# Traces of eight batched 2176 × 2176 matrix products

A Trainium2 kernel in Tile, and a series of changes to it. Each change is traced through the code, then its result is given.

For each of 8 batches the kernel sums the elementwise product of the transpose of `a[n]` with `b[n]`, which equals the trace of the product. `gp` loads rows of `a` and `b` as bf16 into `five`, `a_six` and `b_six`; `pe` transposes `a` in 26 tiles per batch through three PSUM `slots`, and the scalar and vector engines copy the tiles into `at`. For batches 0 to 6 `dve` multiplies and sums `at` with `five` and `b_six` into `sums`; for the last batch `b` arrives in nine pieces, shared between `dve` and matmuls accumulated in `trace_ps`. Hand-written semaphores order the work inside one critical section: `moved` opens loaded rows to `pe`, `made` and `free` pass the slots, `product` frees `five` and `b_six`, and `d_late` covers the pieces. `sp` stores the eight sums and a closing wait on `stored` holds the end.

## The reference

~~~python
import numpy as np
def setup_inputs():
    B, N = 8, 2176
    return {
        "a": np.random.randn(B, N, N).astype(np.float32),
        "b": np.random.randn(B, N, N).astype(np.float32),
    }
def reference(a, b):
    prod = np.matmul(a, b)
    traces = np.diagonal(prod, axis1=1, axis2=2).sum(axis=-1)
    return traces.astype(np.float32)
import numpy as _np_drawn
_drawn = setup_inputs
def setup_inputs():
    _np_drawn.random.seed(228853995)
    return _drawn()
~~~

## The kernel

This version passes the check below.

~~~python
from contextlib import ExitStack
import concourse.bass as bass
import concourse.tile as tile
from concourse import mybir
from concourse._compat import with_exitstack
class Counted:
    def __init__(self, nc, name):
        self.sem, self.count = nc.alloc_semaphore(name), 0
    def by(self, ins, n=1):
        ins.then_inc(self.sem, n)
        self.count += n
        return self.count
@with_exitstack
def kernel_body(
    ctx: ExitStack,
    tc: tile.TileContext,
    a: bass.AP,
    b: bass.AP,
    out: bass.AP,
):
    nc = tc.nc
    P = 128
    BATCH, N, N2 = a.shape
    assert N == N2 and N % P == 0
    NT = N // P
    SIX, FIVE = 6, 5
    TWICE = 2 * SIX
    assert TWICE + FIVE == NT
    LAST = BATCH - 1
    bf16 = mybir.dt.bfloat16
    f32 = mybir.dt.float32
    MUL, ADD = mybir.AluOpType.mult, mybir.AluOpType.add
    SLOTS = 3
    HALF = 8 * P
    const = ctx.enter_context(tc.tile_pool(name="const", bufs=1))
    big = ctx.enter_context(tc.tile_pool(name="big", bufs=1))
    psum = ctx.enter_context(tc.tile_pool(name="psum", bufs=1, space=bass.MemoryType.PSUM))
    at = big.tile([P, NT, N], bf16, tag="at")
    a_six = big.tile([P, TWICE, N], bf16, tag="a_six")
    b_six = big.tile([P, TWICE, N], bf16, tag="b_six")
    five = big.tile([P, FIVE, N], bf16, tag="five")
    identity32 = const.tile([P, P], f32, tag="identity32")
    identity16 = const.tile([P, P], bf16, tag="identity16")
    ones = const.tile([P, 1], f32, tag="ones")
    sums = const.tile([P, 2 * LAST], f32, tag="sums")
    late = const.tile([P, 8], f32, tag="late")
    diagonal = const.tile([P, P], bf16, tag="diagonal")
    result = const.tile([P, BATCH], f32, tag="result")
    slots = [psum.tile([P, 8, P], f32, tag=f"aT{k}", name=f"aT{k}") for k in range(SLOTS)]
    trace_ps = psum.tile([P, P], f32, tag="trace")
    total = psum.tile([1, 2 * LAST + 1], f32, tag="total")
    groups = [(0, SIX), (SIX * P, SIX), (TWICE * P, FIVE)]
    def tiles_of(rows, start, m):
        words = rows.bitcast(f32)
        dst = at[:, :, start:start + P * m].rearrange("q v (p r) -> q v p r", r=m)
        pairs, singles = [], []
        for first, bm in groups:
            v = first // P
            if bm % 2 == 0:
                for t in range(bm // 2):
                    pairs.append((v + 2 * t, first // 2 + t, bm // 2))
            else:
                singles += [(v + r, first + r, bm) for r in range(bm)]
        for v, c0, step in pairs:
            yield (
                [(f32, r, words[:, r, c0:c0 + step * (P - 1) + 1:step]) for r in range(m)],
                dst[:, v:v + 2, :, :],
                lambda ps: ps[:, 0:m, :].bitcast(bf16).rearrange("q r (p s) -> q s p r", s=2),
            )
        each = 16 // m
        for at0 in range(0, len(singles), each):
            some = singles[at0:at0 + each]
            yield (
                [
                    (bf16, n * m + r, rows[:, r, c0:c0 + step * (P - 1) + 1:step])
                    for n, (_, c0, step) in enumerate(some) for r in range(m)
                ],
                dst[:, some[0][0]:some[0][0] + len(some), :, :],
                lambda ps, k=len(some): ps.bitcast(bf16).rearrange("q a b -> q (a b)")[
                    :, 0:k * m * P
                ].rearrange("q (n r p) -> q n p r", r=m, p=P),
            )
    six_tiles = [
        t for g in range(2)
        for t in tiles_of(a_six[:, g * SIX:(g + 1) * SIX, :], g * SIX * P, SIX)
    ]
    five_tiles = list(tiles_of(five, TWICE * P, FIVE))
    tiles = five_tiles + six_tiles
    EACH, HEAD = len(tiles), len(five_tiles)
    SECOND = HEAD + len(six_tiles) // 2
    on_vector = [n for n in range(EACH) if n % 4 == 3]
    on_scalar = [n for n in range(EACH) if n % 4 != 3]
    def flat(t):
        return t.rearrange("p r k -> p (r k)")
    def six(src):
        return src[0:TWICE * P, :].rearrange("(g p r) k -> p g (r k)", g=2, r=SIX)
    def rows_of(src, start, m, r0, r1):
        return src[start:start + P * m, :].rearrange("(p r) k -> p (r k)", r=m)[:, r0 * N:r1 * N]
    by_twos = "p (g r) k -> p g (r k)"
    def last_b(v):
        if v < TWICE:
            return b_six[:, v, :]
        return five[:, v - TWICE, :]
    class Piece:
        def __init__(self, v0, v1, lo=0, hi=N, parts=((0, P),)):
            self.v0, self.v1, self.lo, self.hi, self.parts = v0, v1, lo, hi, parts
            t, base = (b_six, 0) if v0 < TWICE else (five, TWICE)
            start, m = next((s, m) for s, m in groups if s <= v0 * P < s + m * P)
            r0, r1 = v0 - start // P, v1 - start // P
            assert r1 <= m and (v1 - v0 == 1 or (lo, hi) == (0, N))
            self.dst = flat(t[:, v0 - base:v1 - base, :])[:, lo:hi + (v1 - v0 - 1) * N]
            src = b[LAST, start:start + P * m, :].rearrange("(p r) k -> p (r k)", r=m)
            self.src = src[:, r0 * N + lo:(r1 - 1) * N + hi]
    pieces = [
        Piece(0, 6), Piece(6, 10), Piece(10, 12), Piece(12, 14), Piece(14, 15, parts=((0, 8), (8, 120), (120, P))),
        Piece(15, 16),
        Piece(16, 17, 6 * P, N), Piece(16, 17, 2 * P, 6 * P), Piece(16, 17, 0, 2 * P),
    ]
    shares = [
        (0, N, 0), (0, N, 0), (0, 0, 7), (0, 0, 6), (0, N, 0), (HALF, N, 2),
        (6 * P, 11 * P, 0), (0, 0, 0), (0, 0, 0),
    ]
    words, middle = flat(b_six[:, 0:2, :].bitcast(f32)), N // 2
    nc.scalar.dma_start(out=words, in_=rows_of(a[0], TWICE * P, FIVE, 0, 1))
    nc.scalar.copy(out=five[:, 0, :middle], in_=words[:, :middle])
    nc.vector.tensor_copy(out=five[:, 0, middle:], in_=words[:, middle:])
    with tc.tile_critical(no_gpsimd_drain=True) as section:
        def counted(name):
            return Counted(nc, name)
        d_a6, d_a5, d_b6, d_b5 = (counted(f"load_{x}") for x in ("a6", "a5", "b6", "b5"))
        d_half = [counted(f"half{g}") for g in range(2)]
        d_late = [counted(f"late{n}") for n in range(len(pieces))]
        zeros, ready = counted("zeros"), counted("ready")
        moved, made = nc.alloc_semaphore("moved"), nc.alloc_semaphore("made")
        free = [nc.alloc_semaphore(f"free{k}") for k in range(SLOTS)]
        scalar_done, vector_done = counted("scalar_done"), counted("vector_done")
        product, early, added = counted("product"), counted("early"), counted("added")
        parts, summed, resulted = counted("parts"), counted("summed"), counted("resulted")
        stored, idle = counted("stored"), nc.alloc_semaphore("idle")
        gp = nc.gpsimd
        arrivals = []
        def fetch(count, dst, src, opens=0):
            reached = count.by(gp.dma_start(out=dst, in_=src), 16)
            if opens:
                arrivals.append((count.sem, reached, opens))
        for n in range(BATCH):
            if n == 0:
                fetch(d_a5, flat(five[:, 1:FIVE, :]), rows_of(a[0], TWICE * P, FIVE, 1, FIVE), 1)
            else:
                gp.wait_ge(product.sem, 2 * n - 1)
                fetch(d_a5, flat(five), rows_of(a[n], TWICE * P, FIVE, 0, FIVE), 1)
                gp.wait_ge(made, EACH * n)
            if n < LAST:
                fetch(d_a6, a_six.rearrange(by_twos, g=2), six(a[n]), 2)
            else:
                for g in range(2):
                    fetch(
                        d_half[g], flat(a_six[:, g * SIX:(g + 1) * SIX, :]),
                        rows_of(a[n], g * SIX * P, SIX, 0, SIX), 1,
                    )
            if n == 0:
                tc.wait_critical_data_deps()
                gp.wait_ge(zeros.sem, 2)
                for t in (identity32, identity16):
                    ready.by(gp.affine_select(
                        out=t, in_=t, compare_op=mybir.AluOpType.not_equal, fill=1.0, base=0,
                        pattern=[[-1, P]], channel_multiplier=1,
                    ))
            if n < LAST:
                gp.wait_ge(made, EACH * n + HEAD)
                fetch(d_b5, flat(five), rows_of(b[n], TWICE * P, FIVE, 0, FIVE))
                if n:
                    gp.wait_ge(product.sem, 2 * n)
                fetch(d_b6, b_six.rearrange(by_twos, g=2), six(b[n]))
                continue
            gp.wait_ge(product.sem, 2 * n)
            for k, piece in enumerate(pieces):
                if piece.v0 == TWICE:
                    gp.wait_ge(made, EACH * n + HEAD)
                for p0, p1 in piece.parts:
                    fetch(d_late[k], piece.dst[p0:p1], piece.src[p0:p1])
        for _ in range(20):
            gp.sem_inc(idle)
        gp.drain()
        sp = nc.sync
        for sem, reached, opens in arrivals:
            sp.wait_ge(sem, reached)
            sp.sem_inc(moved, opens)
        pe = nc.tensor
        pe.wait_ge(ready.sem, 3)
        for k in range(SLOTS):
            pe.sem_inc(free[k])
        with pe.Fori(0, BATCH):
            for n, (moves, _, _) in enumerate(tiles):
                if n in (0, HEAD, SECOND):
                    pe.wait_ge(moved, 1).then_inc(moved, -1)
                ps = slots[n % SLOTS]
                pe.wait_ge(free[n % SLOTS], 1).then_inc(free[n % SLOTS], -1)
                for dtype, place, src in moves:
                    if dtype == f32:
                        last = pe.transpose(ps[:, place, :], src, identity32)
                    else:
                        ps16 = ps.bitcast(bf16).rearrange("q a b -> q (a b)")
                        last = pe.transpose(ps16[:, place * P:(place + 1) * P], src, identity16)
                last.then_inc(made, 1)
        pe.wait_ge(product.sem, 2 * LAST)
        early.by(pe.matmul(total[:, 0:2 * LAST], ones, sums, start=True, stop=True))
        pe.wait_ge(scalar_done.sem, BATCH)
        pe.wait_ge(vector_done.sem, BATCH)
        work = []
        for k, (piece, (lo, hi, more)) in enumerate(zip(pieces, shares)):
            mine = []
            for v in range(piece.v0, piece.v1):
                row = last_b(v)
                for c in range(piece.lo, piece.hi, P):
                    if not lo <= c < hi:
                        mine.append((k, at[:, v, c:c + P], row[:, c:c + P]))
            work += mine
            if more:
                x = at[:, piece.v1 - 1, :]
                work += [(k, x[:, 0:P], x[:, 0:4 * P])] * more
        waited, real = -1, [w for w in work if w[2].shape[-1] == P]
        for w in work:
            k, x, y = w
            if k != waited:
                pe.wait_ge(d_late[k].sem, d_late[k].count)
                waited = k
            if y.shape[-1] == P:
                ins = pe.matmul(trace_ps, x, y, start=w is real[0], stop=w is real[-1])
            else:
                pe.matmul(slots[0][:, 0:4, :], x, y, start=True, stop=True)
        added.by(ins)
        act = nc.scalar
        for n in range(BATCH):
            for t in on_scalar:
                _, dst, view = tiles[t]
                if t == on_scalar[0] and n:
                    act.wait_ge(product.sem, 2 * n)
                act.wait_ge(made, EACH * n + t + 1)
                ins = act.copy(out=dst, in_=view(slots[t % SLOTS]))
                if t != on_scalar[-1]:
                    ins.then_inc(free[t % SLOTS], 1)
                else:
                    scalar_done.by(ins)
        dve = nc.vector
        ready.by(dve.memset(ones, 1.0))
        for t in (identity32, identity16):
            zeros.by(dve.memset(t, 0.0))
        def multiply_reduce(x, y, acc, out=None):
            return dve.tensor_tensor_reduce(
                out=x if out is None else out, in0=x, in1=y, scale=1.0, scalar=0.0,
                op0=MUL, op1=ADD, accum_out=acc,
            )
        for n in range(BATCH):
            for t in on_vector:
                _, dst, view = tiles[t]
                if t == on_vector[0] and n:
                    dve.wait_ge(product.sem, 2 * n)
                dve.wait_ge(made, EACH * n + t + 1)
                ins = dve.tensor_copy(out=dst, in_=view(slots[t % SLOTS]))
                if t != on_vector[-1]:
                    ins.then_inc(free[t % SLOTS], 1)
                else:
                    vector_done.by(ins)
            dve.wait_ge(vector_done.sem, n + 1).then_inc(free[on_vector[-1] % SLOTS], 1)
            dve.wait_ge(scalar_done.sem, n + 1).then_inc(free[on_scalar[-1] % SLOTS], 1)
            if n == LAST:
                continue
            for k, (load, t, v0) in enumerate(((d_b5, five, TWICE), (d_b6, b_six, 0))):
                dve.wait_ge(load.sem, 16 * (n + 1))
                product.by(multiply_reduce(
                    flat(at[:, v0:v0 + t.shape[1], :]), flat(t), sums[:, 2 * n + k:2 * n + k + 1],
                ))
        dve.wait_ge(early.sem, 1)
        dve.reduce_sum(
            out=result[:1, 0:LAST],
            in_=total[:, 0:2 * LAST].rearrange("o (b n) -> o b n", n=2),
            axis=mybir.AxisListType.X,
        )
        cols = 0
        for k, (piece, (lo, hi, _)) in enumerate(zip(pieces, shares)):
            if hi > lo:
                dve.wait_ge(d_late[k].sem, d_late[k].count)
                t, base = (b_six, 0) if piece.v0 < TWICE else (five, TWICE)
                if piece.v1 - piece.v0 > 1:
                    x = flat(at[:, piece.v0:piece.v1, :])
                    y = flat(t[:, piece.v0 - base:piece.v1 - base, :])
                else:
                    x, y = at[:, piece.v0, lo:hi], last_b(piece.v0)[:, lo:hi]
                parts.by(multiply_reduce(x, y, late[:, cols:cols + 1]))
                cols += 1
        dve.wait_ge(added.sem, 1)
        parts.by(multiply_reduce(identity32, trace_ps, late[:, cols:cols + 1], out=diagonal))
        cols += 1
        for c in range(cols):
            pe.wait_ge(parts.sem, c + 1)
            ins = pe.matmul(
                total[:, 2 * LAST:], ones, late[:, c:c + 1], start=c == 0, stop=c == cols - 1,
            )
        summed.by(ins)
        dve.wait_ge(summed.sem, 1)
        resulted.by(dve.tensor_copy(out=result[:1, LAST:], in_=total[:, 2 * LAST:]))
        sp.wait_ge(resulted.sem, 1)
        stored.by(sp.dma_start(
            out=out.rearrange("(a b) -> a b", a=1), in_=result[:1, :],
        ), 16)
    landed = gp.to_reg(16)
    awaited = gp.wait_ge(stored.sem, landed).then_inc(stored.sem, 1)
    tc.add_manual_dep(
        awaited.ins, section.name,
        mybir.DependencyInfo(mybir.DependencyClass.NoSync, mybir.DependencyReason.DATA),
    )
_INS = ['a', 'b']
_OUTS = [((8,), 'float32')]
def kernel(**inputs):
    import numpy as _np
    import concourse.bacc as _bacc
    import concourse.tile as _tile
    from concourse import mybir as _mybir
    from concourse.bass_utils import run_bass_kernel_spmd as _run
    nc = _bacc.Bacc("TRN2", target_bir_lowering=False, num_devices=1)
    arrays, args = {}, []
    for name in _INS:
        a = _np.ascontiguousarray(inputs[name])
        if a.dtype.kind in "iu":
            a = a.astype(_np.int64)
        arrays[f"in_{name}_dram"] = a
        args.append(nc.dram_tensor(f"in_{name}_dram", a.shape, _mybir.dt.from_np(a.dtype), kind="ExternalInput").ap())
    for i, (shape, dtype) in enumerate(_OUTS):
        dt = _mybir.dt.from_np(_np.dtype(dtype))
        args.append(nc.dram_tensor(f"out_{i}_dram", shape, dt, kind="ExternalOutput").ap())
    with _tile.TileContext(nc) as tc:
        kernel_body(tc, *args)
    r = _run(nc, [arrays], core_ids=[0])
    got = tuple(r.results[0][f"out_{i}_dram"] for i in range(len(_OUTS)))
    return got[0]
~~~

## The check

Each version is built for the chip and then run in the instruction-level simulator with its race detector on. The run must end, and the outputs must be finite and agree with the reference within bounds. A version can fail by a data race (a PSUM bank conflict among them), a semaphore race, a deadlock, NaN or inf, wrong values, a read of memory that it has not written, or a refusal by the build. The simulator fills memory that was never written with NaN and refuses most reads of bytes that still belong to an earlier tile. Tile gives a tile its slot at its first write; tiles of one tag take their slots in the order in which the code first writes them, while other ready work may be reordered; a deadlock over slots is found when the kernel is built.

## Change 1, to the kernel above

~~~diff
--- before.py
+++ after.py
@@ -304,8 +304,8 @@
         stored.by(sp.dma_start(
             out=out.rearrange("(a b) -> a b", a=1), in_=result[:1, :],
         ), 16)
-    landed = gp.to_reg(16)
-    awaited = gp.wait_ge(stored.sem, landed).then_inc(stored.sem, 1)
+    landed = sp.to_reg(16)
+    awaited = sp.wait_ge(stored.sem, landed).then_inc(stored.sem, 1)
     tc.add_manual_dep(
         awaited.ins, section.name,
         mybir.DependencyInfo(mybir.DependencyClass.NoSync, mybir.DependencyReason.DATA),
~~~

The closing wait on `stored` and the register `landed` it compares against move from the `gp` queue to the `sp` queue, with the manual dependency on `section` kept. Two things are to be checked: whether the wait on `sp` comes after the `dma_start` that raises `stored`, and whether the kernel's end still follows the landing of `out` and the end of the work queued on `gp`.

Inside the section `sp` runs `sp.wait_ge(resulted.sem, 1)` and then the `sp.dma_start` of `result[:1, :]`, which adds 16 to `stored`. The new wait stands after the `with` block, and `tc.add_manual_dep` ties it to `section.name`, so it is placed behind the section and behind that `dma_start` on the same queue. Its own `then_inc` of 1 comes only once it has passed, so the 16 it needs is the transfer's own, complete only when all the data has landed.

On `gp` the section ends with the loads of the nine pieces, twenty `gp.sem_inc(idle)` and `gp.drain()`. `dve` waits for pieces 0, 1, 4, 5 and 6 and `pe` for 2, 3, 5, 6, 7 and 8, all before `resulted` is raised, so every load has landed before the store is issued. The last instructions on `gp` run out by themselves. The drain and barrier at the kernel's tail then join `gp` with `sp`, whose queue gets there only after `out` has landed.

Verdict: it passes the check.

Result: the version passed the check.

## Change 2, on top of change 1

~~~diff
--- before.py
+++ after.py
@@ -48,6 +48,7 @@
     result = const.tile([P, BATCH], f32, tag="result")
     slots = [psum.tile([P, 8, P], f32, tag=f"aT{k}", name=f"aT{k}") for k in range(SLOTS)]
     trace_ps = psum.tile([P, P], f32, tag="trace")
+    near_ps = psum.tile([P // 2, P // 2], f32, tag="near")
     total = psum.tile([1, 2 * LAST + 1], f32, tag="total")
     groups = [(0, SIX), (SIX * P, SIX), (TWICE * P, FIVE)]
     def tiles_of(rows, start, m):
@@ -116,9 +117,10 @@
         Piece(15, 16),
         Piece(16, 17, 6 * P, N), Piece(16, 17, 2 * P, 6 * P), Piece(16, 17, 0, 2 * P),
     ]
+    NEAR = len(pieces) - 2
     shares = [
         (0, N, 0), (0, N, 0), (0, 0, 7), (0, 0, 6), (0, N, 0), (HALF, N, 2),
-        (6 * P, 11 * P, 0), (0, 0, 0), (0, 0, 0),
+        (7 * P, 11 * P, 0), (0, 0, 0), (0, 0, 0),
     ]
     words, middle = flat(b_six[:, 0:2, :].bitcast(f32)), N // 2
     nc.scalar.dma_start(out=words, in_=rows_of(a[0], TWICE * P, FIVE, 0, 1))
@@ -134,7 +136,8 @@
         moved, made = nc.alloc_semaphore("moved"), nc.alloc_semaphore("made")
         free = [nc.alloc_semaphore(f"free{k}") for k in range(SLOTS)]
         scalar_done, vector_done = counted("scalar_done"), counted("vector_done")
-        product, early, added = counted("product"), counted("early"), counted("added")
+        product, early = counted("product"), counted("early")
+        added = [counted(f"added{x}") for x in range(2)]
         parts, summed, resulted = counted("parts"), counted("summed"), counted("resulted")
         stored, idle = counted("stored"), nc.alloc_semaphore("idle")
         gp = nc.gpsimd
@@ -209,27 +212,33 @@
         pe.wait_ge(vector_done.sem, BATCH)
         work = []
         for k, (piece, (lo, hi, more)) in enumerate(zip(pieces, shares)):
-            mine = []
+            wide = P if k < NEAR else P // 2
             for v in range(piece.v0, piece.v1):
                 row = last_b(v)
-                for c in range(piece.lo, piece.hi, P):
+                for c in range(piece.lo, piece.hi, wide):
                     if not lo <= c < hi:
-                        mine.append((k, at[:, v, c:c + P], row[:, c:c + P]))
-            work += mine
+                        acc = trace_ps if k < NEAR else near_ps
+                        work.append((k, acc, at[:, v, c:c + wide], row[:, c:c + wide]))
             if more:
                 x = at[:, piece.v1 - 1, :]
-                work += [(k, x[:, 0:P], x[:, 0:4 * P])] * more
-        waited, real = -1, [w for w in work if w[2].shape[-1] == P]
+                work += [(k, None, x[:, 0:P], x[:, 0:4 * P])] * more
+        waited = -1
+        ends = [
+            (next(w for w in work if w[1] is acc), next(w for w in work[::-1] if w[1] is acc))
+            for acc in (trace_ps, near_ps)
+        ]
         for w in work:
-            k, x, y = w
+            k, acc, x, y = w
             if k != waited:
                 pe.wait_ge(d_late[k].sem, d_late[k].count)
                 waited = k
-            if y.shape[-1] == P:
-                ins = pe.matmul(trace_ps, x, y, start=w is real[0], stop=w is real[-1])
-            else:
+            if acc is None:
                 pe.matmul(slots[0][:, 0:4, :], x, y, start=True, stop=True)
-        added.by(ins)
+                continue
+            first, final = ends[k >= NEAR]
+            ins = pe.matmul(acc, x, y, start=w is first, stop=w is final)
+            if w is final:
+                added[k >= NEAR].by(ins)
         act = nc.scalar
         for n in range(BATCH):
             for t in on_scalar:
@@ -289,13 +298,20 @@
                     x, y = at[:, piece.v0, lo:hi], last_b(piece.v0)[:, lo:hi]
                 parts.by(multiply_reduce(x, y, late[:, cols:cols + 1]))
                 cols += 1
-        dve.wait_ge(added.sem, 1)
-        parts.by(multiply_reduce(identity32, trace_ps, late[:, cols:cols + 1], out=diagonal))
-        cols += 1
+        heights = [P] * cols
+        for done, acc in zip(added, (trace_ps, near_ps)):
+            h = acc.shape[0]
+            dve.wait_ge(done.sem, 1)
+            parts.by(multiply_reduce(
+                identity32[:h, :h], acc, late[:h, cols:cols + 1], out=diagonal[:h, :h],
+            ))
+            heights.append(h)
+            cols += 1
         for c in range(cols):
             pe.wait_ge(parts.sem, c + 1)
             ins = pe.matmul(
-                total[:, 2 * LAST:], ones, late[:, c:c + 1], start=c == 0, stop=c == cols - 1,
+                total[:, 2 * LAST:], ones[:heights[c]], late[:heights[c], c:c + 1],
+                start=c == 0, stop=c == cols - 1,
             )
         summed.by(ins)
         dve.wait_ge(summed.sem, 1)
~~~

The products of the last two pieces become 64-wide blocks accumulated in a new PSUM tile `near_ps` with its own `added` semaphore, and column block 6 of row 16 moves to the tensor engine. Two things are to be checked: whether `slots`, `trace_ps`, `near_ps` and `total` fit together in PSUM's banks, and whether every column of row 16 is counted exactly once.

Each of the three `slots` is `[P, 8, P]` in f32: 8 × 128 × 4 = 4096 bytes per partition, two banks of 2 KiB, so the three take six banks. `trace_ps` needs 512 bytes per partition, `near_ps` 64 × 4 = 256 and `total` 15 × 4 = 60, but a PSUM tile is padded to a whole bank, and each has its own tag in a pool with `bufs=1`. The sum is 6 + 1 + 1 + 1 = 9 banks, 18 KiB. The Trainium skill, page "PSUM — Partial Sum Buffer", gives a partition 8 banks, 16 KiB. The version it starts from filled exactly eight, so the pool no longer fits and the build refuses it.

In row 16, `dve` takes `(7 * P, 11 * P, 0)`, four blocks. `pe` adds block 6 and blocks 11 to 16 into `trace_ps`, seven blocks. Pieces 7 and 8 give twelve 64-wide blocks over columns 0 to `6 * P`, six blocks. 4 + 7 + 6 = 17, each counted once, so the columns are right and the ninth bank alone decides.

Verdict: the build refuses it.

Result: the version was refused by the build.

~~~text
ValueError: Not enough space for pool "psum" with 18 kb per partition, max_allocated=0 in MemoryType.PSUM. There was 8 banks left
  Pool allocated at kernel.py:37
  line 349, in kernel: kernel_body(tc, *args)
~~~

## Change 3, to the kernel above

~~~diff
--- before.py
+++ after.py
@@ -266,7 +266,7 @@
             dve.wait_ge(scalar_done.sem, n + 1).then_inc(free[on_scalar[-1] % SLOTS], 1)
             if n == LAST:
                 continue
-            for k, (load, t, v0) in enumerate(((d_b5, five, TWICE), (d_b6, b_six, 0))):
+            for k, (load, t, v0) in enumerate(((d_b6, b_six, 0), (d_b5, five, TWICE))):
                 dve.wait_ge(load.sem, 16 * (n + 1))
                 product.by(multiply_reduce(
                     flat(at[:, v0:v0 + t.shape[1], :]), flat(t), sums[:, 2 * n + k:2 * n + k + 1],
@@ -280,7 +280,7 @@
         cols = 0
         for k, (piece, (lo, hi, _)) in enumerate(zip(pieces, shares)):
             if hi > lo:
-                dve.wait_ge(d_late[k].sem, d_late[k].count)
+                dve.wait_ge(d_late[k].sem, 16)
                 t, base = (b_six, 0) if piece.v0 < TWICE else (five, TWICE)
                 if piece.v1 - piece.v0 > 1:
                     x = flat(at[:, piece.v0:piece.v1, :])
@@ -304,12 +304,7 @@
         stored.by(sp.dma_start(
             out=out.rearrange("(a b) -> a b", a=1), in_=result[:1, :],
         ), 16)
-    landed = gp.to_reg(16)
-    awaited = gp.wait_ge(stored.sem, landed).then_inc(stored.sem, 1)
-    tc.add_manual_dep(
-        awaited.ins, section.name,
-        mybir.DependencyInfo(mybir.DependencyClass.NoSync, mybir.DependencyReason.DATA),
-    )
+        sp.wait_ge(stored.sem, 16)
 _INS = ['a', 'b']
 _OUTS = [((8,), 'float32')]
 def kernel(**inputs):
~~~

The two products of each batch swap order, the vector engine waits for 16 on every `d_late[k]`, and the wait on `stored` moves into the section on `sp`. Two things are to be checked: whether `product` at `2 * n - 1` means the multiply reading `five` is finished before `five` is refilled, and whether 16 on `d_late[k]` covers every part of the piece `dve` reads.

In the new order `k == 0` is `(d_b6, b_six, 0)`. In batch 0 the multiply reading `b_six` raises `product` to 1, and the one reading `five` raises it to 2. `gp` opens batch 1 with `gp.wait_ge(product.sem, 2 * n - 1)`, which asks for 1, and then `fetch(d_a5, flat(five), ...)` overwrites all of `five` with rows of `a[1]`. The earlier `gp.wait_ge` calls are on `zeros` and on `made` at 8, both met before batch 0 multiplies anything.

So the refill may start once `b_six` has been read, while the multiply of `five` is only next on `dve`. The load writes `five` under that read: a data race, and on a chip rows of `a[1]` could enter the sum of batch 0.

`Piece(14, 15, ...)` is loaded in three `parts`, so `d_late[4].count` is 48 and `dve` reads all 128 partitions. Waiting for 16 there is a second fault, but it belongs to batch 7, and the refill of batch 1 is met first. The `sp` wait follows its own `dma_start` and does no harm.

Verdict: it fails with a data race.

Result: the version failed with a data race.

~~~text
RaceCondition: Single-core race (core 0)
WRITE(five_67) without proper synchronization with prior op READ(five_67) which is DVE instruction #13, but this WRITE is only synchronized with DVE instructions through #12. The current op is SDMA packets on SWDGE queue 0 (qPoolDynamic) engines 0,1,2,3,4,5,6,7,8,9,10,11,12,13,14,15 (#4 on engine 0).
Prior Instruction I-906 : DVE TENSOR_TENSOR_REDUCE wait:S[load_b5]>=16 out=[dt.bfloat16@at_64_set+26112:[[36992, 128], [1, 10880]], dt.float32@sums_71_set+1:[[14, 128], [1, 1]]] in=[dt.bfloat16@at_64_set+26112:[[36992, 128], [1, 10880]], dt.bfloat16@five_67_set:[[10880, 128], [1, 10880]], 0, 1] isa_opcode=174 verify=True op_name=TENSOR_TENSOR_REDUCE rd1_en=True subdim=0 shape=CustomDveShape.TTSS imm2=0.0 row=1 perf_max=0 stateful=False 
[cut]
~~~

## Change 4, on top of change 1

~~~diff
--- before.py
+++ after.py
@@ -44,10 +44,11 @@
     ones = const.tile([P, 1], f32, tag="ones")
     sums = const.tile([P, 2 * LAST], f32, tag="sums")
     late = const.tile([P, 8], f32, tag="late")
-    diagonal = const.tile([P, P], bf16, tag="diagonal")
+    diagonals = [const.tile([h, h], bf16, tag=f"diagonal{h}", name=f"diagonal{h}") for h in (P, P // 2)]
     result = const.tile([P, BATCH], f32, tag="result")
     slots = [psum.tile([P, 8, P], f32, tag=f"aT{k}", name=f"aT{k}") for k in range(SLOTS)]
     trace_ps = psum.tile([P, P], f32, tag="trace")
+    near_ps = slots[1][:P // 2, 0, :P // 2]
     total = psum.tile([1, 2 * LAST + 1], f32, tag="total")
     groups = [(0, SIX), (SIX * P, SIX), (TWICE * P, FIVE)]
     def tiles_of(rows, start, m):
@@ -116,9 +117,10 @@
         Piece(15, 16),
         Piece(16, 17, 6 * P, N), Piece(16, 17, 2 * P, 6 * P), Piece(16, 17, 0, 2 * P),
     ]
+    NEAR = len(pieces) - 2
     shares = [
         (0, N, 0), (0, N, 0), (0, 0, 7), (0, 0, 6), (0, N, 0), (HALF, N, 2),
-        (6 * P, 11 * P, 0), (0, 0, 0), (0, 0, 0),
+        (7 * P, 11 * P, 0), (0, 0, 0), (0, 0, 0),
     ]
     words, middle = flat(b_six[:, 0:2, :].bitcast(f32)), N // 2
     nc.scalar.dma_start(out=words, in_=rows_of(a[0], TWICE * P, FIVE, 0, 1))
@@ -134,7 +136,8 @@
         moved, made = nc.alloc_semaphore("moved"), nc.alloc_semaphore("made")
         free = [nc.alloc_semaphore(f"free{k}") for k in range(SLOTS)]
         scalar_done, vector_done = counted("scalar_done"), counted("vector_done")
-        product, early, added = counted("product"), counted("early"), counted("added")
+        product, early = counted("product"), counted("early")
+        added = [counted(f"added{x}") for x in range(2)]
         parts, summed, resulted = counted("parts"), counted("summed"), counted("resulted")
         stored, idle = counted("stored"), nc.alloc_semaphore("idle")
         gp = nc.gpsimd
@@ -209,27 +212,33 @@
         pe.wait_ge(vector_done.sem, BATCH)
         work = []
         for k, (piece, (lo, hi, more)) in enumerate(zip(pieces, shares)):
-            mine = []
+            wide = P if k < NEAR else P // 2
             for v in range(piece.v0, piece.v1):
                 row = last_b(v)
-                for c in range(piece.lo, piece.hi, P):
+                for c in range(piece.lo, piece.hi, wide):
                     if not lo <= c < hi:
-                        mine.append((k, at[:, v, c:c + P], row[:, c:c + P]))
-            work += mine
+                        acc = trace_ps if k < NEAR else near_ps
+                        work.append((k, acc, at[:, v, c:c + wide], row[:, c:c + wide]))
             if more:
                 x = at[:, piece.v1 - 1, :]
-                work += [(k, x[:, 0:P], x[:, 0:4 * P])] * more
-        waited, real = -1, [w for w in work if w[2].shape[-1] == P]
+                work += [(k, None, x[:, 0:P], x[:, 0:4 * P])] * more
+        waited = -1
+        ends = [
+            (next(w for w in work if w[1] is acc), next(w for w in work[::-1] if w[1] is acc))
+            for acc in (trace_ps, near_ps)
+        ]
         for w in work:
-            k, x, y = w
+            k, acc, x, y = w
             if k != waited:
                 pe.wait_ge(d_late[k].sem, d_late[k].count)
                 waited = k
-            if y.shape[-1] == P:
-                ins = pe.matmul(trace_ps, x, y, start=w is real[0], stop=w is real[-1])
-            else:
+            if acc is None:
                 pe.matmul(slots[0][:, 0:4, :], x, y, start=True, stop=True)
-        added.by(ins)
+                continue
+            first, final = ends[k >= NEAR]
+            ins = pe.matmul(acc, x, y, start=w is first, stop=w is final)
+            if w is final:
+                added[k >= NEAR].by(ins)
         act = nc.scalar
         for n in range(BATCH):
             for t in on_scalar:
@@ -289,13 +298,20 @@
                     x, y = at[:, piece.v0, lo:hi], last_b(piece.v0)[:, lo:hi]
                 parts.by(multiply_reduce(x, y, late[:, cols:cols + 1]))
                 cols += 1
-        dve.wait_ge(added.sem, 1)
-        parts.by(multiply_reduce(identity32, trace_ps, late[:, cols:cols + 1], out=diagonal))
-        cols += 1
+        heights = [P] * cols
+        for done, acc, diagonal in zip(added, (trace_ps, near_ps), diagonals):
+            h = acc.shape[0]
+            dve.wait_ge(done.sem, 1)
+            parts.by(multiply_reduce(
+                identity32[:h, :h], acc, late[:h, cols:cols + 1], out=diagonal[:h, :h],
+            ))
+            heights.append(h)
+            cols += 1
         for c in range(cols):
             pe.wait_ge(parts.sem, c + 1)
             ins = pe.matmul(
-                total[:, 2 * LAST:], ones, late[:, c:c + 1], start=c == 0, stop=c == cols - 1,
+                total[:, 2 * LAST:], ones[:heights[c]], late[:heights[c], c:c + 1],
+                start=c == 0, stop=c == cols - 1,
             )
         summed.by(ins)
         dve.wait_ge(summed.sem, 1)
~~~

The last two pieces are accumulated as 64-wide blocks in `near_ps`, a view of `slots[1]`, with a second `added` semaphore, a second `diagonals` tile and column block 6 moved to the tensor engine. Two things are to be checked: whether the last transposes in `slots[1]` are copied out before `near_ps` is written, and whether the final matmuls read only written rows of `late`.

`EACH` is 8 + 18 = 26, and `slots[1]` takes the tiles with `n % 3 == 1`, the last being 25. Since 25 % 4 is 1, tile 25 is `on_scalar[-1]`, and its copy raises `scalar_done` once per batch. `pe.wait_ge(scalar_done.sem, BATCH)` asks for 8 before any entry of `work`, so the copy of batch 7 is complete before a matmul writes `near_ps`. Tile 22, the one before in that slot, was released through `free[1]`. The fillers write `slots[0]` and `trace_ps` has its own bank, so the starting matmul of `near_ps` clears written bits of neither.

`dve` reduces pieces 0, 1, 4, 5 and 6 into columns 0 to 4 of `late`, then `trace_ps` into column 5, all over 128 rows. The reduction over `near_ps` waits for `added[1]` and writes `late[:64, 6:7]`. `heights` is six times 128 and then 64, so the last matmul reads `ones[:64]` and `late[:64, 6:7]`. Each waits for `parts` at `c + 1`, so only written rows are read.

Verdict: it passes the check.

Result: the version passed the check.

## Change 5, on top of change 4

~~~diff
--- before.py
+++ after.py
@@ -49,7 +49,7 @@
     slots = [psum.tile([P, 8, P], f32, tag=f"aT{k}", name=f"aT{k}") for k in range(SLOTS)]
     trace_ps = psum.tile([P, P], f32, tag="trace")
     near_ps = slots[1][:P // 2, 0, :P // 2]
-    total = psum.tile([1, 2 * LAST + 1], f32, tag="total")
+    total = psum.tile([1, 2 * LAST + 8], f32, tag="total")
     groups = [(0, SIX), (SIX * P, SIX), (TWICE * P, FIVE)]
     def tiles_of(rows, start, m):
         words = rows.bitcast(f32)
@@ -190,7 +190,7 @@
             sp.wait_ge(sem, reached)
             sp.sem_inc(moved, opens)
         pe = nc.tensor
-        pe.wait_ge(ready.sem, 3)
+        pe.wait_ge(ready.sem, 4)
         for k in range(SLOTS):
             pe.sem_inc(free[k])
         with pe.Fori(0, BATCH):
@@ -253,6 +253,7 @@
                     scalar_done.by(ins)
         dve = nc.vector
         ready.by(dve.memset(ones, 1.0))
+        ready.by(dve.memset(late, 0.0))
         for t in (identity32, identity16):
             zeros.by(dve.memset(t, 0.0))
         def multiply_reduce(x, y, acc, out=None):
@@ -275,7 +276,7 @@
             dve.wait_ge(scalar_done.sem, n + 1).then_inc(free[on_scalar[-1] % SLOTS], 1)
             if n == LAST:
                 continue
-            for k, (load, t, v0) in enumerate(((d_b5, five, TWICE), (d_b6, b_six, 0))):
+            for k, (load, t, v0) in enumerate(((d_b6, b_six, 0), (d_b5, five, TWICE))):
                 dve.wait_ge(load.sem, 16 * (n + 1))
                 product.by(multiply_reduce(
                     flat(at[:, v0:v0 + t.shape[1], :]), flat(t), sums[:, 2 * n + k:2 * n + k + 1],
@@ -289,7 +290,7 @@
         cols = 0
         for k, (piece, (lo, hi, _)) in enumerate(zip(pieces, shares)):
             if hi > lo:
-                dve.wait_ge(d_late[k].sem, d_late[k].count)
+                dve.wait_ge(d_late[k].sem, 16)
                 t, base = (b_six, 0) if piece.v0 < TWICE else (five, TWICE)
                 if piece.v1 - piece.v0 > 1:
                     x = flat(at[:, piece.v0:piece.v1, :])
@@ -298,30 +299,24 @@
                     x, y = at[:, piece.v0, lo:hi], last_b(piece.v0)[:, lo:hi]
                 parts.by(multiply_reduce(x, y, late[:, cols:cols + 1]))
                 cols += 1
-        heights = [P] * cols
         for done, acc, diagonal in zip(added, (trace_ps, near_ps), diagonals):
             h = acc.shape[0]
             dve.wait_ge(done.sem, 1)
             parts.by(multiply_reduce(
-                identity32[:h, :h], acc, late[:h, cols:cols + 1], out=diagonal[:h, :h],
+                identity32[:h, :h], acc, late[:h, cols:cols + 1], out=diagonal,
             ))
-            heights.append(h)
             cols += 1
-        for c in range(cols):
-            pe.wait_ge(parts.sem, c + 1)
-            ins = pe.matmul(
-                total[:, 2 * LAST:], ones[:heights[c]], late[:heights[c], c:c + 1],
-                start=c == 0, stop=c == cols - 1,
-            )
-        summed.by(ins)
+        tail = total[:, 2 * LAST:2 * LAST + cols]
+        pe.wait_ge(parts.sem, cols)
+        summed.by(pe.matmul(tail, ones, late[:, 0:cols], start=True, stop=True))
         dve.wait_ge(summed.sem, 1)
-        resulted.by(dve.tensor_copy(out=result[:1, LAST:], in_=total[:, 2 * LAST:]))
+        resulted.by(dve.reduce_sum(out=result[:1, LAST:], in_=tail, axis=mybir.AxisListType.X))
         sp.wait_ge(resulted.sem, 1)
         stored.by(sp.dma_start(
             out=out.rearrange("(a b) -> a b", a=1), in_=result[:1, :],
         ), 16)
-    landed = sp.to_reg(16)
-    awaited = sp.wait_ge(stored.sem, landed).then_inc(stored.sem, 1)
+    landed = act.to_reg(16)
+    awaited = act.wait_ge(stored.sem, landed).then_inc(stored.sem, 1)
     tc.add_manual_dep(
         awaited.ins, section.name,
         mybir.DependencyInfo(mybir.DependencyClass.NoSync, mybir.DependencyReason.DATA),
~~~

The batch products swap order, `dve` waits for 16 on each `d_late[k]`, a zeroed `late` is summed by one matmul and a reduction, and the closing wait moves to `act`. Two things are to be checked: whether `product` at `2 * n - 1` means `five` has been read before its refill, and whether 16 on `d_late[k]` covers every part of the piece `dve` reads.

With `(d_b6, b_six, 0)` first, batch 0 brings `product` to 1 when `b_six` has been read and to 2 when `five` has been read. `gp` enters batch 1 through `gp.wait_ge(product.sem, 2 * n - 1)`, a wait for 1, and then issues `fetch(d_a5, flat(five), ...)`, which writes every byte of `five`. At that count `dve` has finished only the `b_six` multiply; the multiply of `at[:, 12:17, :]` with the rows of `b[0]` in `five` follows it. The load is ordered behind the first multiply and not behind the second, so it writes `five` while `dve` still has to read it. That is a data race, and on a chip batch 0 could get a wrong sum.

The load of piece 4 is three `fetch` calls, so its count is 48, and `dve` takes all its columns on 128 partitions. A wait for 16 covers a third of that count. This second fault stands in batch 7, long after the refill of batch 1, which is met first. The zeroed `late`, the wider `total` and the `act` wait play no part in it.

Verdict: it fails with a data race.

Result: the version failed with a data race.

~~~text
RaceCondition: Single-core race (core 0)
WRITE(five_67) without proper synchronization with prior op READ(five_67) which is DVE instruction #14, but this WRITE is only synchronized with DVE instructions through #13. The current op is SDMA packets on SWDGE queue 0 (qPoolDynamic) engines 0,1,2,3,4,5,6,7,8,9,10,11,12,13,14,15 (#4 on engine 0).
Prior Instruction I-915 : DVE TENSOR_TENSOR_REDUCE wait:S[load_b5]>=16 out=[dt.bfloat16@at_64_set+26112:[[36992, 128], [1, 10880]], dt.float32@sums_71_set+1:[[14, 128], [1, 1]]] in=[dt.bfloat16@at_64_set+26112:[[36992, 128], [1, 10880]], dt.bfloat16@five_67_set:[[10880, 128], [1, 10880]], 0, 1] isa_opcode=174 verify=True op_name=TENSOR_TENSOR_REDUCE rd1_en=True subdim=0 shape=CustomDveShape.TTSS imm2=0.0 row=1 perf_max=0 stateful=False 
[cut]
~~~

## Change 6, to the kernel above

~~~diff
--- before.py
+++ after.py
@@ -223,7 +223,7 @@
         for w in work:
             k, x, y = w
             if k != waited:
-                pe.wait_ge(d_late[k].sem, d_late[k].count)
+                pe.wait_ge(d_late[k].sem, 16)
                 waited = k
             if y.shape[-1] == P:
                 ins = pe.matmul(trace_ps, x, y, start=w is real[0], stop=w is real[-1])
~~~

The tensor engine's wait before each piece of the last batch compares `d_late[k]` with 16 in place of its full count. Two things are to be checked: whether every piece with an entry in `work` is loaded by a single `fetch`, and whether `dve` waits for all `parts` of the piece that is loaded by several.

`shares` gives pieces 0, 1 and 4 the entry `(0, N, 0)`: `if not lo <= c < hi` rejects every column and `more` is 0, so they put nothing into `work`. Pieces 2 and 3 give all their columns, piece 5 columns 0 to `8 * P`, piece 6 those from `11 * P`, and pieces 7 and 8 all of theirs. For these six `parts` is the default `((0, P),)`, one `fetch` each, and `count.by(..., 16)` leaves the count at 16. A transfer issued from `gp` reaches 16 only when all 16 DMA engines have posted, each after its own data. So 16 is the full count of every piece `pe` waits for.

`Piece(14, 15, ...)` is piece 4, loaded for partitions 0 to 8, 8 to 120 and 120 to 128, so `d_late[4].count` is 48. Its reader is `dve`, through `at[:, 14, :]` and `five[:, 2, :]`, and `dve.wait_ge(d_late[k].sem, d_late[k].count)` is untouched and asks for 48. All three parts have landed before that read.

Verdict: it passes the check.

Result: the version passed the check.

## Change 7, on top of change 4

~~~diff
--- before.py
+++ after.py
@@ -44,11 +44,11 @@
     ones = const.tile([P, 1], f32, tag="ones")
     sums = const.tile([P, 2 * LAST], f32, tag="sums")
     late = const.tile([P, 8], f32, tag="late")
-    diagonals = [const.tile([h, h], bf16, tag=f"diagonal{h}", name=f"diagonal{h}") for h in (P, P // 2)]
+    diagonal = const.tile([P, P], bf16, tag="diagonal")
     result = const.tile([P, BATCH], f32, tag="result")
     slots = [psum.tile([P, 8, P], f32, tag=f"aT{k}", name=f"aT{k}") for k in range(SLOTS)]
     trace_ps = psum.tile([P, P], f32, tag="trace")
-    near_ps = slots[1][:P // 2, 0, :P // 2]
+    near_ps = psum.tile([P // 2, P // 2], f32, tag="near")
     total = psum.tile([1, 2 * LAST + 1], f32, tag="total")
     groups = [(0, SIX), (SIX * P, SIX), (TWICE * P, FIVE)]
     def tiles_of(rows, start, m):
@@ -299,11 +299,11 @@
                 parts.by(multiply_reduce(x, y, late[:, cols:cols + 1]))
                 cols += 1
         heights = [P] * cols
-        for done, acc, diagonal in zip(added, (trace_ps, near_ps), diagonals):
+        for done, acc in zip(added, (trace_ps, near_ps)):
             h = acc.shape[0]
             dve.wait_ge(done.sem, 1)
             parts.by(multiply_reduce(
-                identity32[:h, :h], acc, late[:h, cols:cols + 1], out=diagonal[:h, :h],
+                identity32[:h, :h], acc, late[:h, cols:cols + 1], out=diagonal,
             ))
             heights.append(h)
             cols += 1
~~~

`near_ps` becomes a PSUM tile of its own in place of a view of `slots[1]`, and both diagonal reductions write one whole `[P, P]` tile `diagonal`. Two things are to be checked: whether `slots`, `trace_ps`, `near_ps` and `total` fit together in PSUM's banks, and whether the output `diagonal` matches the shape of `identity32[:h, :h]` and `acc` in both reductions.

The three `slots` take 4096 bytes per partition each, six banks of 2 KiB. `trace_ps`, `near_ps` and `total` are padded to one bank each, which makes nine against the eight that PSUM has. This is a fault that would refuse the build. A tile is symbolic at its `psum.tile(...)` call, though, and gets memory only afterwards, while an instruction's operands are compared as its call runs in `kernel_body`.

`diagonal` is now one `[P, P]` tile, passed whole as `out`. In the first pass `acc` is `trace_ps`, `h` is 128, and `identity32[:h, :h]`, `acc` and `diagonal` all have 128 partitions. In the second pass `acc` is `near_ps`, `h` is 64, so `identity32[:64, :64]` and `acc` have 64 partitions and `late[:64, cols:cols + 1]` has 64, but `out=diagonal` has 128. An elementwise reduction takes one number of partitions for all its operands, so `dve.tensor_tensor_reduce` refuses the second call. It is reached while the body is still being traced, before the nine banks are laid out.

Verdict: the build refuses it.

Result: the version was refused by the build.

~~~text
AssertionError: custom_op TENSOR_TENSOR_REDUCE: partition size mismatch: AP[0] has 128 partitions, AP[1] has 64 partitions
  line 349, in kernel: kernel_body(tc, *args)
  line 305, in kernel_body: parts.by(multiply_reduce(
  line 259, in multiply_reduce: return dve.tensor_tensor_reduce(
~~~

## Change 8, on top of change 6

~~~diff
--- before.py
+++ after.py
@@ -192,7 +192,7 @@
             pe.sem_inc(free[k])
         with pe.Fori(0, BATCH):
             for n, (moves, _, _) in enumerate(tiles):
-                if n in (0, HEAD, SECOND):
+                if n in (0, HEAD):
                     pe.wait_ge(moved, 1).then_inc(moved, -1)
                 ps = slots[n % SLOTS]
                 pe.wait_ge(free[n % SLOTS], 1).then_inc(free[n % SLOTS], -1)
~~~

The tensor engine no longer takes a count from `moved` at tile `SECOND`, so it takes two per batch. Two things are to be checked: whether the counts `sp` adds to `moved` in a batch are all taken in that batch, so that each wait stands for its own load, and whether `d_half[1]` has landed before the last batch's tiles from `SECOND` on are transposed.

In batch 0 `sp` adds 1 to `moved` when `d_a5` arrives and 2 when `d_a6` arrives, three in all. `pe` now takes one at tile 0 and one at `HEAD`, which is 8, so one count is left over. In batch 1 the wait at tile 0 asks for 1 and passes on that leftover. The other wait there, on `free[0]`, is met by the copy of tile 24 of batch 0.

Meanwhile `gp` loads rows of `b[0]` into `five` once `made` reaches 8, and refills it with `a[1]` only after `product` reaches 1. Tile 0 of batch 1 transposes out of `five`, and nothing it has waited for covers either load. `pe` reads `five` while the `d_b5` load may still be writing it: a data race, and on a chip rows of `b` could be transposed as `a`.

In batch 7 the tiles from `SECOND`, 17, read the half of `a_six` that `d_half[1]` fills. By then `pe` has taken 16 counts of the 24 added, so this half is not awaited either. That second fault comes six batches later.

Verdict: it fails with a data race.

Result: the version failed with a data race.

~~~text
RaceCondition: Single-core race (core 0)
READ(five_67) without proper synchronization with prior op WRITE(five_67) that updates load_b5 to 16, but this READ only waited on load_b5 >= 0. The prior op is SDMA packets on SWDGE queue 0 (qPoolDynamic) engines 0,1,2,3,4,5,6,7,8,9,10,11,12,13,14,15 (#2 on engine 0).
Prior Instruction I-96 :  PL DMACopy wait:S[made]>=8 out=[dt.bfloat16@five_67_set:[[10880, 128], [1, 10880]]] in=[dt.float32@in_b_dram_set+3342336:[[10880, 128], [1, 10880]]] queue=qPoolDynamic mode=Copy oob_is_err=True cce_op=AluOpType.bypass single_packet=False ant_dge_precooked=False  update:S[load_b5]+=16
[cut]
~~~

## Change 9, to the kernel above

~~~diff
--- before.py
+++ after.py
@@ -280,7 +280,7 @@
         cols = 0
         for k, (piece, (lo, hi, _)) in enumerate(zip(pieces, shares)):
             if hi > lo:
-                dve.wait_ge(d_late[k].sem, d_late[k].count)
+                dve.wait_ge(d_late[k].sem, 16)
                 t, base = (b_six, 0) if piece.v0 < TWICE else (five, TWICE)
                 if piece.v1 - piece.v0 > 1:
                     x = flat(at[:, piece.v0:piece.v1, :])
@@ -304,12 +304,7 @@
         stored.by(sp.dma_start(
             out=out.rearrange("(a b) -> a b", a=1), in_=result[:1, :],
         ), 16)
-    landed = gp.to_reg(16)
-    awaited = gp.wait_ge(stored.sem, landed).then_inc(stored.sem, 1)
-    tc.add_manual_dep(
-        awaited.ins, section.name,
-        mybir.DependencyInfo(mybir.DependencyClass.NoSync, mybir.DependencyReason.DATA),
-    )
+        sp.wait_ge(stored.sem, 16)
 _INS = ['a', 'b']
 _OUTS = [((8,), 'float32')]
 def kernel(**inputs):
~~~

The vector engine waits for 16 on each `d_late[k]` in place of its full count, and the closing wait on `stored` moves from `gp` after the section to `sp` inside it. Two things are to be checked: whether 16 on `d_late[k]` covers every part of the piece `dve` reads, and whether the wait on `sp` holds the kernel's end until `out` has landed.

`Piece(14, 15, ...)` has `parts=((0, 8), (8, 120), (120, P))`, so `gp` issues three `fetch` calls on `d_late[4]`, back to back, and the count ends at 48. `shares[4]` is `(0, N, 0)`: `dve` multiplies `at[:, 14, :]` with `five[:, 2, :]` on all 128 partitions. It now waits for 16. The Trainium skill, page "DMA: Bandwidth & Descriptors", says that each of 16 engines posts its own +1, and that with two transfers in flight on one semaphore the later one's early increments can fill the count of the earlier one.

So 16 can be reached by the first part alone, or by a mix of increments from all three, and it does not say which. The wait has no single event that meets it, a semaphore race, and `dve` may read partitions where `five[:, 2, :]` still holds rows of `a`. A chip is harmed in the same way.

The new `sp.wait_ge(stored.sem, 16)` follows the `dma_start` on the same queue, and `stored` gets its 16 from that one transfer, so it holds the end until `out` has landed.

Verdict: it fails with a semaphore race.

Result: the version failed with a semaphore race.

~~~text
SemaphoreRace: DVE (I-1043) waits for semaphore $110 late4 >= 16, which can be met by Pool (I-157) (incremented it to 16) and also by Pool (I-159) (incremented it to 48): on hardware the wait may pass after either.
~~~

## Change 10, to the kernel above

~~~diff
--- before.py
+++ after.py
@@ -266,7 +266,7 @@
             dve.wait_ge(scalar_done.sem, n + 1).then_inc(free[on_scalar[-1] % SLOTS], 1)
             if n == LAST:
                 continue
-            for k, (load, t, v0) in enumerate(((d_b5, five, TWICE), (d_b6, b_six, 0))):
+            for k, (load, t, v0) in enumerate(((d_b6, b_six, 0), (d_b5, five, TWICE))):
                 dve.wait_ge(load.sem, 16 * (n + 1))
                 product.by(multiply_reduce(
                     flat(at[:, v0:v0 + t.shape[1], :]), flat(t), sums[:, 2 * n + k:2 * n + k + 1],
@@ -280,7 +280,7 @@
         cols = 0
         for k, (piece, (lo, hi, _)) in enumerate(zip(pieces, shares)):
             if hi > lo:
-                dve.wait_ge(d_late[k].sem, d_late[k].count)
+                dve.wait_ge(d_late[k].sem, 16)
                 t, base = (b_six, 0) if piece.v0 < TWICE else (five, TWICE)
                 if piece.v1 - piece.v0 > 1:
                     x = flat(at[:, piece.v0:piece.v1, :])
@@ -304,12 +304,9 @@
         stored.by(sp.dma_start(
             out=out.rearrange("(a b) -> a b", a=1), in_=result[:1, :],
         ), 16)
-    landed = gp.to_reg(16)
-    awaited = gp.wait_ge(stored.sem, landed).then_inc(stored.sem, 1)
-    tc.add_manual_dep(
-        awaited.ins, section.name,
-        mybir.DependencyInfo(mybir.DependencyClass.NoSync, mybir.DependencyReason.DATA),
-    )
+    landed = nc.alloc_registers('landed', engines=[mybir.EngineType.Pool])
+    nc.regs_mov(landed, 16)
+    gp.wait_ge(stored.sem, landed)
 _INS = ['a', 'b']
 _OUTS = [((8,), 'float32')]
 def kernel(**inputs):
~~~

The batch products swap order, `dve` waits for 16 on each `d_late[k]`, and the closing `gp` wait uses an allocated register, without the increment or manual dependency. Two things are to be checked: whether `product` at `2 * n - 1` means `five` has been read before its refill, and whether the `gp` wait on `stored` is placed after the section's work on `gp`.

With `b_six` multiplied first, `product` reaches 1 before `five` has been read, and `gp` refills `five` in batch 1 on that 1. This is a fault, as is the 16 against a count of 48 on `d_late[4]`, but both lie behind the first loads of `gp`.

The closing `gp.wait_ge(stored.sem, landed)` depends only on `nc.regs_mov(landed, 16)`; the manual dependency on `section` is gone. The section has to follow the load of `words` and the two copies into `five`, while the wait is ready from the start, and ready work may be reordered. It takes its place on `gp` ahead of the section's work.

There the circle closes. `gp` holds at `stored` 16, so neither the `d_a5` load nor the two `affine_select` run. `sp` waits for `d_a5` at 16 and adds nothing to `moved`. `pe` waits for `ready` at 3 and has 1, from `ones`. `act` waits for `made` at 1 and `dve` at 4, both at 0. `resulted` stays 0, the store is not issued, and `stored` stays 0: a deadlock.

Verdict: it deadlocks.

Result: the version deadlocked.

~~~text
DeadlockException: Deadlock detected!
simulate(): machine quiescent with 23 timeline(s) still parked — deadlock:
  core 0 I-1099: parked on SemWait { wait: SyncWait { sync_type: semaphore, id: 130, ant_name: Some("stored"), wait_mode: sem_ge_reg, wait_value: None, wait_reg: Some("Pool_landed") }, receive_overhead_ns: 8 }
  core 0 I-186: parked on SemWait { wait: SyncWait { sync_type: semaphore, id: 101, ant_name: Some("load_a5"), wait_mode: sem_ge_imm, wait_value: Some(16), wait_reg: None }, receive_overhead_ns: 0 }
  core 0 I-220: parked on SemWait { wait: SyncWait { sync_type: semaphore, id: 116, ant_name: Some("ready"), wait_mode: sem_ge_imm, wait_value: Some(3), wait_reg: None }, receive_overhead_ns: 12 }
[cut]
~~~

## Change 11, on top of change 4

~~~diff
--- before.py
+++ after.py
@@ -49,7 +49,7 @@
     slots = [psum.tile([P, 8, P], f32, tag=f"aT{k}", name=f"aT{k}") for k in range(SLOTS)]
     trace_ps = psum.tile([P, P], f32, tag="trace")
     near_ps = slots[1][:P // 2, 0, :P // 2]
-    total = psum.tile([1, 2 * LAST + 1], f32, tag="total")
+    total = psum.tile([1, 2 * LAST + 8], f32, tag="total")
     groups = [(0, SIX), (SIX * P, SIX), (TWICE * P, FIVE)]
     def tiles_of(rows, start, m):
         words = rows.bitcast(f32)
@@ -190,7 +190,7 @@
             sp.wait_ge(sem, reached)
             sp.sem_inc(moved, opens)
         pe = nc.tensor
-        pe.wait_ge(ready.sem, 3)
+        pe.wait_ge(ready.sem, 4)
         for k in range(SLOTS):
             pe.sem_inc(free[k])
         with pe.Fori(0, BATCH):
@@ -253,6 +253,7 @@
                     scalar_done.by(ins)
         dve = nc.vector
         ready.by(dve.memset(ones, 1.0))
+        ready.by(dve.memset(late, 0.0))
         for t in (identity32, identity16):
             zeros.by(dve.memset(t, 0.0))
         def multiply_reduce(x, y, acc, out=None):
@@ -298,30 +299,24 @@
                     x, y = at[:, piece.v0, lo:hi], last_b(piece.v0)[:, lo:hi]
                 parts.by(multiply_reduce(x, y, late[:, cols:cols + 1]))
                 cols += 1
-        heights = [P] * cols
         for done, acc, diagonal in zip(added, (trace_ps, near_ps), diagonals):
             h = acc.shape[0]
             dve.wait_ge(done.sem, 1)
             parts.by(multiply_reduce(
-                identity32[:h, :h], acc, late[:h, cols:cols + 1], out=diagonal[:h, :h],
+                identity32[:h, :h], acc, late[:h, cols:cols + 1], out=diagonal,
             ))
-            heights.append(h)
             cols += 1
-        for c in range(cols):
-            pe.wait_ge(parts.sem, c + 1)
-            ins = pe.matmul(
-                total[:, 2 * LAST:], ones[:heights[c]], late[:heights[c], c:c + 1],
-                start=c == 0, stop=c == cols - 1,
-            )
-        summed.by(ins)
+        tail = total[:, 2 * LAST:2 * LAST + cols]
+        pe.wait_ge(parts.sem, cols)
+        summed.by(pe.matmul(tail, ones, late[:, 0:cols], start=True, stop=True))
         dve.wait_ge(summed.sem, 1)
-        resulted.by(dve.tensor_copy(out=result[:1, LAST:], in_=total[:, 2 * LAST:]))
+        resulted.by(dve.reduce_sum(out=result[:1, LAST:], in_=tail, axis=mybir.AxisListType.X))
         sp.wait_ge(resulted.sem, 1)
         stored.by(sp.dma_start(
             out=out.rearrange("(a b) -> a b", a=1), in_=result[:1, :],
         ), 16)
-    landed = sp.to_reg(16)
-    awaited = sp.wait_ge(stored.sem, landed).then_inc(stored.sem, 1)
+    landed = act.to_reg(16)
+    awaited = act.wait_ge(stored.sem, landed).then_inc(stored.sem, 1)
     tc.add_manual_dep(
         awaited.ins, section.name,
         mybir.DependencyInfo(mybir.DependencyClass.NoSync, mybir.DependencyReason.DATA),
~~~

`late` is zeroed at the start, one matmul sums all its used columns into a wider `total` and a reduction finishes the sum, the diagonal outputs become whole tiles, and the closing wait moves to `act`. Two things are to be checked: whether every row of `late` the matmul reads is zeroed or holds its final sum, and whether `tail` leaves `early`'s columns of `total` intact until read.

`dve.memset(late, 0.0)` covers all 8 columns on 128 partitions and is one of four increments of `ready`, with the memset of `ones` and two `affine_select`. `pe` waits for 4 before it raises `made`, and `dve` waits for `made` before any reduction, so the zeros land first. Six reductions fill columns 0 to 5 on 128 rows; the one over `near_ps` fills `late[:64, 6:7]`, and rows 64 to 127 there keep zero. `cols` is 7, and `pe.wait_ge(parts.sem, cols)` needs all seven increments before `late[:, 0:cols]` is read.

`early` wrote columns 0 to 13 of `total`; `tail` is columns 14 to 20 of 22 in the same bank. By the Trainium skill, page "PSUM — Partial Sum Buffer", a starting matmul clears written bits over the bank and leaves data alone. The `reduce_sum` over columns 0 to 13 also precedes the seven reductions on the strict FIFO of `dve`, so it has read them before `pe` goes on. The reduction of `tail` waits for `summed`, and the `act` wait keeps its edge to `section`.

Verdict: it passes the check.

Result: the version passed the check.
